# A change to a kernel

A Trainium2 kernel in raw Bass. Each change is traced through the code before it is run; then its result is given, and at the end why.

## The inputs

From the reference program:

~~~python
D_MODEL = 1024
BATCH = 1
SEQ = 256
DEPTH = 2
DEC_BATCH = 8
DEC_SEQ = 1
PAST_LEN = 2048
PAGE_SIZE = 128
HEAD_DIM = 64
D_A = 3 * D_MODEL // 8
D_B = D_MODEL // 4
D_C = D_MODEL - D_A - D_B
N_HEADS_B = D_B // HEAD_DIM
CONV_A = 3
CONV_C = 31
CHUNK = 128
D_IN = 3 * D_A + 2 * D_B + 2 * D_C
D_PLE = 256
D_FF = 11 * D_MODEL // 4
N_EXPERTS = 8
TOP_K = 2
D_EXPERT = 2 * D_MODEL
N_DENSE = (DEPTH + 1) // 2
N_MOE = DEPTH // 2
EPS = 1e-6
kernel_name = 'hybrid_conv_chunkmlp_conformer_decoder_step'
_drawn_inputs = setup_inputs
def setup_inputs(seed: int = 0) -> dict:
    key = jax.random.key(seed)
    ks = iter(jax.random.split(key, 40))
    f32 = jnp.float32
    def nrm(shape, scale):
        return jax.random.normal(next(ks), shape, f32) * scale
    def gain(shape):
        return 1.0 + nrm(shape, 0.05)
    return {
        'x_prompt': nrm((BATCH, SEQ, D_MODEL), 1.0),
        'x_sample': nrm((DEC_BATCH, DEC_SEQ, D_MODEL), 1.0),
        'state_conv_a': nrm((DEPTH, DEC_BATCH, CONV_A - 1, D_A), 1.0),
        'state_conv_c': nrm((DEPTH, DEC_BATCH, CONV_C - 1, D_C), 1.0),
        'p_prompt': nrm((DEPTH, BATCH, SEQ, D_PLE), 1.0),
        'p_sample': nrm((DEPTH, DEC_BATCH, DEC_SEQ, D_PLE), 1.0),
        'g_mix': gain((DEPTH, D_MODEL)),
        'w_in': nrm((DEPTH, D_MODEL, D_IN), D_MODEL ** -0.5),
        'w_conv_a': nrm((DEPTH, CONV_A, D_A), CONV_A ** -0.5),
        'w_s': nrm((DEPTH, N_HEADS_B, CHUNK, CHUNK), CHUNK ** -0.5),
        'b_s': 1.0 + nrm((DEPTH, N_HEADS_B, CHUNK), 0.1),
        'g_ln_b': gain((DEPTH, D_B)),
        'b_ln_b': nrm((DEPTH, D_B), 0.02),
        'w_conv_c': nrm((DEPTH, CONV_C, D_C), CONV_C ** -0.5),
        'b_conv_c': nrm((DEPTH, D_C), 0.02),
        'g_ln_c': gain((DEPTH, D_C)),
        'b_ln_c': nrm((DEPTH, D_C), 0.02),
        'g_out': gain((DEPTH, D_MODEL)),
        'w_o': nrm((DEPTH, D_MODEL, D_MODEL), D_MODEL ** -0.5),
        'g_ffn': gain((DEPTH, D_MODEL)),
        'w_ff_gate': nrm((N_DENSE, D_MODEL, D_FF), D_MODEL ** -0.5),
        'w_ff_up': nrm((N_DENSE, D_MODEL, D_FF), D_MODEL ** -0.5),
        'w_ff_down': nrm((N_DENSE, D_FF, D_MODEL), D_FF ** -0.5),
        'w_router': nrm((N_MOE, D_MODEL, N_EXPERTS), D_MODEL ** -0.5),
        'w_ex_gate': nrm((N_MOE, N_EXPERTS, D_MODEL, D_EXPERT), D_MODEL ** -0.5),
        'w_ex_up': nrm((N_MOE, N_EXPERTS, D_MODEL, D_EXPERT), D_MODEL ** -0.5),
        'w_ex_down': nrm((N_MOE, N_EXPERTS, D_EXPERT, D_MODEL), D_EXPERT ** -0.5),
        'g_ple': gain((DEPTH, D_MODEL)),
        'w_ple_gate': nrm((DEPTH, D_MODEL, D_MODEL), D_MODEL ** -0.5),
        'w_ple_proj': nrm((DEPTH, D_PLE, D_MODEL), D_PLE ** -0.5),
        'g_final': gain((D_MODEL,)),
    }
def setup_inputs(seed=0):
    import zlib
    import numpy as np
    out = dict(_drawn_inputs(seed))
    spreads = {}
    factors = {'b_ln_b': 2.878, 'b_ln_c': 2.879, 'g_ple': 5.619}
    for name, (base, spread) in spreads.items():
        noise = np.random.default_rng([zlib.crc32(name.encode()), seed]).standard_normal(out[name].shape)
        drawn = base * np.exp(spread * noise) if base else spread * noise
        out[name] = __import__('jax').numpy.asarray(drawn.astype(out[name].dtype))
    for name, factor in factors.items():
        out[name] = (out[name] * factor).astype(out[name].dtype)
    return out
~~~

## The kernel

This version passes the check below. Parts that the changes do not touch are left out, as marked.

~~~python
from contextlib import ExitStack
import concourse.bass as bass
from concourse import mybir
F32 = mybir.dt.float32
I32 = mybir.dt.int32
ALU = mybir.AluOpType
ACT = mybir.ActivationFunctionType
AX_X = mybir.AxisListType.X
P = 128
D_MODEL, SEQ, DEPTH, NB = 1024, 256, 2, 8
HEAD = 64
D_A, D_B = 3 * D_MODEL // 8, D_MODEL // 4
D_C = D_MODEL - D_A - D_B
TAPS_A, TAPS_C = 3, 31
D_PLE, D_FF, N_EXP, D_EXP = 256, 11 * D_MODEL // 4, 8, 2 * D_MODEL
EPS = 1e-6
T = SEQ + NB
KD = D_MODEL // P
CA, CB, CC = D_A // P, D_B // P, D_C // P
NHEAD = D_B // HEAD
CHUNKS = SEQ // P
KF, KE, KP = D_FF // P, D_EXP // P, D_PLE // P
TT = CHUNKS + 1
TOKS = [P] * CHUNKS + [NB]
CAP = 96
ROUNDS = -(-T // CAP)
UNITS = ROUNDS * N_EXP
WBLOCKS = 32
RING = 6
PRE_MOE = (2 * (KD * (3 * CA + 2 * CB + 2 * CC) + KP * KD + KD * KD) + 3 * KF * KD + KD * KD) // WBLOCKS
UNIT_SLOTS = 3 * KE * KD // WBLOCKS
GU_SLOTS = 2 * KE * KD // WBLOCKS
TAIL_SLOTS = KD * KD // WBLOCKS
SLOTS = PRE_MOE + N_EXP * UNIT_SLOTS + TAIL_SLOTS
assert UNIT_SLOTS % RING == 0
PAR = {}
_at = 0
for _name, _n in (("g_mix", KD), ("g_ln_b", CB), ("b_ln_b", CB), ("b_conv_c", CC), ("g_ln_c", CC),
                  ("b_ln_c", CC), ("g_out", KD), ("g_ffn", KD), ("g_ple", KD), ("g_final", KD),
                  ("w_conv_a", CA * TAPS_A), ("w_conv_c", CC * TAPS_C), ("b_s", CB * P), ("w00", CB),
                  ("w_sT", NHEAD * P), ("w_router", KD * N_EXP)):
    PAR[_name] = (_at, _n)
    _at += _n
NPAR = _at
NST_A, NST_C = CA * NB * (TAPS_A - 1), CC * NB * (TAPS_C - 1)
N_ZC, N_ZAB = 2 * CC, 3 * CA + 2 * CB
BASE = []
_at = 0
for _l in range(DEPTH):
    _b = {}
    for _name, _n in (("zc", N_ZC), ("zab", N_ZAB), ("pp", KD), ("wo", KD),
                      ("ff", 2 * KF if _l == 0 else 0), ("down", KD if _l == 0 else 0), ("ple", KD)):
        _b[_name] = _at
        _at += _n
    BASE.append(_b)
BANKS = 4
def build(nc, wstream, x_in, p_in, par_in, state_in, y_out, a_prompt, a_sample, c_prompt, c_sample, v_sample):
    with ExitStack() as ctx:
        def sb(name, shape, dt=F32):
            return ctx.enter_context(nc.sbuf_tensor(name, shape, dt))
        def sem(name):
            return ctx.enter_context(nc.semaphore(name))
        ring = sb("ring", [P, RING, WBLOCKS, P])
        h = sb("h", [P, KD, T])
        gh = sb("gh", [P, KD, T])
        sq = sb("sq", [P, KD, T])
# ... lines 67 to 84 left out
        before = sb("before", [P, P])
        ident = sb("ident", [P, P])
        eps = sb("eps", [P, 1])
        iota = sb("iota", [P, CAP])
        lt8 = sb("lt8", [P, N_EXP, N_EXP])
        yn = work[:, 0:KD * T].rearrange("p (c t) -> p c t", t=T)
# ... lines 91 to 95 left out
        _o = TT * D_MODEL
        xg = work[:, _o:_o + KD * CAP].rearrange("p (c t) -> p c t", t=CAP)
        _o += KD * CAP
        hexp = work[:, _o:_o + KE * CAP].rearrange("p (c t) -> p c t", t=CAP)
        cv = sb("cv", [P, CC, T])
        lnb = sb("lnb", [P, CB, T])
        small = sb("small", [P, 2048])
        yT = cv[:, :, :].rearrange("p c t -> p (c t)")[:, 0:KD * CAP].rearrange("p (c t) -> p c t", t=CAP)
        ytok = small[0:CAP, 0:D_MODEL]
        GT = rstd2
        onehot = vtok[:, :, :].rearrange("p j d -> p (j d)")[:, 0:TT * CAP].rearrange("p (j t) -> p j t", t=CAP)
        gated = sb("gated", [P, TT, CAP])
        _s = [D_MODEL]
        def cut(*shape):
            n = 1
            for k in shape:
                n *= k
            v = small[:, _s[0]:_s[0] + n]
            _s[0] += n
            return v if len(shape) == 1 else v.rearrange(
                "p (a b) -> p a b", b=shape[1]) if len(shape) == 2 else v.rearrange(
                "p (a b c) -> p a b c", b=shape[1], c=shape[2])
# ... lines 118 to 125 left out
        top = cut(5, TT)
        place = cut(TT, UNITS + 1)
        member = cut(TT, UNITS + 1)
        weight = cut(TT, UNITS + 1)
        most = cut(1)
        flag = sb("flag", [1, 1], I32)
        assert _s[0] <= 2048
        bank = [ctx.enter_context(nc.psum_tensor(f"bank{i}", [P, 512], F32)) for i in range(8)]
        def col(l, name, i=0):
            o = PAR[name][0] + i
            return par[:, l, o:o + 1]
        def cols(l, name):
            o, n = PAR[name]
            return par[:, l, o:o + n]
        consts = sem("consts_ready")
        loaded = [sem(f"layer_inputs_loaded_{l}") for l in range(DEPTH)]
        x_loaded = sem("x_loaded")
        landed = [sem(f"slot_landed_{i}") for i in range(RING)]
        slots_used = sem("slots_used")
        over_landed = [sem(f"overflow_slot_landed_{i}") for i in range(RING)]
        over_used = sem("overflow_slots_used")
        acc_ready = sem("acc_ready")
        acc_evac = sem("acc_evacuated")
# ... lines 149 to 151 left out
        L = [{n: sem(f"{n}_{l}") for n in (
# ... lines 153 to 156 left out
            "gh_ple", "sq_ple", "ms_ple", "root_ple", "sig_ple", "tails", "w_sT", "y_fin_sq", "y_fin_h")}
            for l in range(DEPTH)]
        F = {n: sem(n) for n in ("ms_fin", "root_fin", "y_fin", "normed", "turned", "ntok", "logits",
                                 "exp_in", "exp_out", "member", "ranks")}
        M = [{n: sem(f"{n}_{k}") for n in (
            "onehot", "gated", "gathered", "xg", "gu_ready", "silu", "gu_free", "gt_turned", "gt", "down",
            "yT", "y_turned", "ytok", "sc_ready", "sc_free")} for k in ("moe", "over")]
        block = ctx.enter_context(nc.Block())
        @block.sync
        def _(sp):
            sp.dma_start(h[:, :, :], x_in).then_inc(x_loaded, 16)
            def layer_inputs(l):
                sp.dma_start(par[:, l, :], par_in[l]).then_inc(loaded[l], 16)
                sp.dma_start(sta[:, l], state_in[l, :, 0:NST_A].rearrange(
                    "p (c b k) -> p c b k", c=CA, b=NB)).then_inc(loaded[l], 16)
                sp.dma_start(stc[:, l], state_in[l, :, NST_A:NST_A + NST_C].rearrange(
                    "p (c b k) -> p c b k", c=CC, b=NB)).then_inc(loaded[l], 16)
                sp.dma_start(pe_in[:, l], p_in[l]).then_inc(loaded[l], 16)
            def load(slot, pos):
                sp.dma_start(ring[:, pos], wstream[slot].rearrange("p (w n) -> p w n", n=P)).then_inc(landed[pos], 16)
            layer_inputs(0)
            for s in range(RING):
                load(s, s)
            layer_inputs(1)
            turns = (PRE_MOE + N_EXP * UNIT_SLOTS) // RING
            with sp.Fori(1, turns) as n:
                for pos in range(RING):
                    sp.wait_ge(slots_used, n * RING + (pos + 1 - RING))
                    sp.dma_start(ring[:, pos], wstream[bass.ds(n * RING + pos, 1)].rearrange(
                        "s p (w n) -> p (s w) n", n=P)).then_inc(landed[pos], 16)
            for s in range(turns * RING, PRE_MOE + N_EXP * UNIT_SLOTS):
                sp.wait_ge(slots_used, s - RING + 1)
                load(s, s % RING)
            sp.wait_ge(flag_ready, 1)
            some = sp.value_load(flag[0:1, 0:1], min_val=0, max_val=1)
            with sp.If(some > 0):
                sp.wait_ge(slots_used, PRE_MOE + N_EXP * UNIT_SLOTS)
                with sp.Fori(0, ROUNDS - 1) as r:
                    with sp.Fori(0, N_EXP) as e:
                        for j in range(UNIT_SLOTS):
                            pos = (PRE_MOE + j) % RING
                            sp.wait_ge(over_used, r * (N_EXP * UNIT_SLOTS) + e * UNIT_SLOTS + (j + 1))
                            sp.dma_start(ring[:, pos], wstream[bass.ds(e * UNIT_SLOTS + (PRE_MOE + j), 1)].rearrange(
                                "s p (w n) -> p (s w) n", n=P)).then_inc(over_landed[pos], 16)
                sp.wait_ge(over_used, (ROUNDS - 1) * N_EXP * UNIT_SLOTS + RING)
            for s in range(SLOTS - TAIL_SLOTS, SLOTS):
                sp.wait_ge(slots_used, s - RING + 1)
                load(s, s % RING)
        @block.gpsimd
        def _(pool):
            for d, t in ones.items():
                pool.memset(t[:, :], 1.0 / d).then_inc(consts, 1)
            pool.memset(eps[:, :], EPS).then_inc(consts, 1)
            pool.memset(ident[:, :], 0.0).then_inc(consts, 1)
            pool.memset(before[:, :], 1.0).then_inc(consts, 1)
            pool.memset(lt8[:, :, :], 1.0).then_inc(consts, 1)
            pool.memset(apad[:, :, 0:TAPS_A - 1], 0.0).then_inc(consts, 1)
            pool.memset(cpad[:, :, 0:TAPS_C - 1], 0.0).then_inc(consts, 1)
            pool.iota(iota[:, :], [[1, CAP]], base=0, channel_multiplier=0,
                      allow_small_or_imprecise_dtypes=True).then_inc(consts, 1)
            n = len(ones) + 7
            pool.wait_ge(consts, n)
            pool.affine_select(out=ident[:, :], in_=ident[:, :], compare_op=ALU.not_equal, fill=1.0,
                               base=0, pattern=[[-1, P]], channel_multiplier=1).then_inc(consts, 1)
            pool.affine_select(out=before[:, :], in_=before[:, :], compare_op=ALU.is_gt, fill=0.0,
                               base=0, pattern=[[1, P]], channel_multiplier=-1).then_inc(consts, 1)
            pool.affine_select(out=lt8[:, :, :], in_=lt8[:, :, :], compare_op=ALU.is_gt, fill=0.0,
                               base=0, pattern=[[1, N_EXP], [-1, N_EXP]], channel_multiplier=0).then_inc(consts, 1)
            for l in range(DEPTH):
                pool.wait_ge(loaded[l], 64)
                v = cols(l, "w_sT").rearrange("p (h t) -> p h t", t=P)
                pool.affine_select(out=v, in_=v, compare_op=ALU.is_ge, fill=0.0, base=0,
                                   pattern=[[0, NHEAD], [1, P]], channel_multiplier=-1).then_inc(L[l]["w_sT"], 1)
            for l in range(DEPTH):
                S = L[l]
                pool.wait_ge(S["glu"], 2 * CC)
                pool.dma_start(c_prompt[l], cpad[:, :, SEQ:SEQ + TAPS_C - 1]).then_inc(stored, 16)
                pool.dma_start(c_sample[l], xc[:, :, :, :]).then_inc(stored, 16)
                pool.wait_ge(S["ln_b"], CB)
                pool.dma_start(v_sample[l], lnb[:, :, SEQ:T]).then_inc(stored, 16)
                pool.wait_ge(S["y_a"], 1)
                pool.dma_start(a_prompt[l], apad[:, :, SEQ:SEQ + TAPS_A - 1]).then_inc(stored, 16)
                pool.dma_start(a_sample[l], xa[:, :, :, :]).then_inc(stored, 16)
                pool.wait_ge(stored, 80 * (l + 1))
                pool.nop().then_inc(S["tails"], 1)
            for c in range(0, KD, 4):
                pool.wait_ge(F["y_fin"], c + 4)
                pool.dma_start(y_out[:, c:c + 4, :], yn[:, c:c + 4, :]).then_inc(stored, 16)
            pool.wait_ge(stored, 16 * (5 * DEPTH + 2))
        def route(pe):
            pe.wait_ge(F["normed"], KD)
            for j in range(TT):
                for half in range(2):
                    b = (2 * j + half) % BANKS
                    if 2 * j + half >= BANKS:
                        pe.wait_ge(F["ntok"], 2 * j + half - BANKS + 1)
                    for c in range(4):
                        k = half * 4 + c
                        mm = pe.transpose(bank[b][0:TOKS[j], c * P:(c + 1) * P], gh[:, k, j * P:j * P + TOKS[j]],
                                          ident[:, :])
                    mm.then_inc(F["turned"], 1)
            wr = cols(1, "w_router").rearrange("p (k e) -> p k e", e=N_EXP)
            for j in range(TT):
                for k in range(KD):
                    mm = pe.matmul(bank[5][0:TOKS[j], j * N_EXP:(j + 1) * N_EXP], gh[:, k, j * P:j * P + TOKS[j]],
                                   wr[:, k, :], start=(k == 0), stop=(k == KD - 1))
            mm.then_inc(F["logits"], 1)
            pe.wait_ge(F["member"], 1)
            for j in range(TT + 1):
                n = TOKS[j] if j < TT else P
                for i in range(min(j, TT - 1) + 1):
                    w = before if i == j else ones[1]
                    mm = pe.matmul(bank[6][0:n, j * N_EXP:(j + 1) * N_EXP], w[0:TOKS[i], 0:n],
                                   member[0:TOKS[i], i, 0:N_EXP], start=(i == 0), stop=(i == min(j, TT - 1)))
            mm.then_inc(F["ranks"], 1)
        def experts(pe, S, units, slot_landed, slot_used, turn, prior):
            def gather():
                for k in range(KD):
                    for j in range(TT):
                        mm = pe.matmul(bank[2 + k // 4][:, (k % 4) * CAP:(k % 4 + 1) * CAP],
                                       ntok[0:TOKS[j], j, k * P:(k + 1) * P], onehot[0:TOKS[j], j, :],
                                       start=(j == 0), stop=(j == TT - 1))
                    if k % 4 == 3:
                        mm.then_inc(S["gathered"], 1)
            def turn_back(u):
                pe.wait_ge(S["yT"], 2 * u + 2)
                for k in range(KD):
                    mm = pe.transpose(bank[2 + k // 4][0:CAP, (k % 4) * P:(k % 4 + 1) * P], yT[:, k, :], ident[:, :])
                    if k % 4 == 3:
                        mm.then_inc(S["y_turned"], 1)
            def add_back(u, ks, last=None):
                for k in ks:
                    if k == 0:
                        pe.wait_ge(S["gt"], u + 1)
                        pe.wait_ge(S["ytok"], 2 * u + 2)
                    pe.wait_ge(S["sc_free"], KD * u + (k + 1))
                    pe.matmul(bank[6 + k % 2][:, 0:T], ytok[:, k * P:(k + 1) * P], GT[0:CAP, :],
                              start=True, stop=True).then_inc(S["sc_ready"], 1)
            pe.wait_ge(S["onehot"], 1)
            gather()
            with pe.Fori(0, units) as u:
                for j in range(UNIT_SLOTS):
                    pos = (PRE_MOE + j) % RING
                    if j < GU_SLOTS:
                        if j == 0:
                            pe.wait_ge(S["xg"], 2 * u + 2)
                        pe.wait_ge(S["gu_free"], GU_SLOTS * u + (j + 1))
                    elif j == GU_SLOTS:
                        pe.wait_ge(S["gu_free"], GU_SLOTS * u + (GU_SLOTS + 2))
                    pe.wait_ge(slot_landed[pos], u * (16 * (UNIT_SLOTS // RING)) + 16 * turn(j))
                    for w in range(WBLOCKS):
                        if j < GU_SLOTS:
                            i, k = divmod(w, KD)
                            mm = pe.matmul(bank[j % 2][:, i * CAP:(i + 1) * CAP], ring[:, pos, w, :], xg[:, k, :],
                                           start=(k == 0), stop=(k == KD - 1))
                        else:
                            d, k = divmod((j - GU_SLOTS) * WBLOCKS + w, KE)
                            mm = pe.matmul(bank[4 + d // 4][:, (d % 4) * CAP:(d % 4 + 1) * CAP], ring[:, pos, w, :],
                                           hexp[:, k, :], start=(k == 0), stop=(k == KE - 1))
                            if k == KE - 1 and d % 4 == 3:
                                mm.then_inc(S["down"], 1)
                        if w == 0:
                            mm.then_inc(slot_used, 1)
                    if j < GU_SLOTS:
                        mm.then_inc(S["gu_ready"], 1)
                    if j == 1:
                        turn_back(u)
                    elif j == 2:
                        add_back(u, range(0, 4))
                    elif j == 3:
                        add_back(u, range(4, 8))
                    elif j == 6:
                        pe.wait_ge(S["sc_free"], KD * u + (KD + 1))
                        for i in range(TT):
                            mm = pe.transpose(bank[6][0:CAP, i * P:i * P + TOKS[i]], gated[0:TOKS[i], i, :],
                                              ident[0:TOKS[i], 0:TOKS[i]])
                        mm.then_inc(S["gt_turned"], 1)
                    elif j == GU_SLOTS - 1:
                        pe.wait_ge(S["onehot"], u + 2)
                        gather()
            turn_back(units)
            add_back(units, range(KD))
        @block.tensor
        def _(pe):
            used = [0]
            def dense_blocks(n_blocks_done, n):
                for b in range(n_blocks_done, n_blocks_done + n):
                    s, w = divmod(b, WBLOCKS)
                    if w == 0:
                        pe.wait_ge(landed[s % RING], 16 * (s // RING + 1))
                    yield ring[:, s % RING, w, :], w == 0 and 0 < s < SLOTS - TAIL_SLOTS
            def project(first_chunk, n_chunks, rhs, k_waits=None):
                for i in range(n_chunks):
                    c = first_chunk + i
                    if c >= BANKS:
                        pe.wait_ge(acc_evac, c - BANKS + 1)
                    for k, (w, tell) in enumerate(dense_blocks(used[0], len(rhs))):
                        if i == 0 and k_waits:
                            pe.wait_ge(*k_waits[k])
                        mm = pe.matmul(bank[c % BANKS][:, 0:T], w, rhs[k], start=(k == 0), stop=(k == len(rhs) - 1))
                        if tell:
                            mm.then_inc(slots_used, 1)
                    mm.then_inc(acc_ready, 1)
                    used[0] += len(rhs)
            def average(out, d, srcs, signal, waits=None):
                for k, s in enumerate(srcs):
                    if waits:
                        pe.wait_ge(waits[0], waits[1] + k)
                    mm = pe.matmul(out[:, 0:T], ones[d][:, :], s, start=(k == 0), stop=(k == len(srcs) - 1))
                mm.then_inc(signal, 1)
            ghs = [gh[:, k, :] for k in range(KD)]
            ghs_mix = [gh_mix[:, k, :] for k in range(KD)]
            pe.wait_ge(consts, len(ones) + 10)
            for l in range(DEPTH):
                S, B = L[l], BASE[l]
                average(bank[4], D_MODEL, [sq[:, k, :] for k in range(KD)], S["ms_mix"], (S["sq_mix"], 1))
                project(B["zc"], N_ZC, ghs_mix, [(S["gh_mix"], k + 1) for k in range(KD)])
                project(B["zab"], 2 * CB, ghs_mix)
                average(bank[5], D_B, [zb[:, c, :] for c in range(CB)], S["mean_b"], (S["gelu"], 1))
                project(B["zab"] + 2 * CB, 2, ghs_mix)
                pe.wait_ge(S["sq_b"], 1)
                average(bank[5], D_B, [sq[:, c, :] for c in range(CB)], S["var_b"])
                project(B["zab"] + 2 * CB + 2, 3 * CA - 2, ghs_mix)
                pe.wait_ge(S["ln_b"], CB)
                for t in range(CHUNKS):
                    for c in range(CB):
                        mm = pe.transpose(bank[5][:, (t * CB + c) * P:(t * CB + c + 1) * P],
                                          lnb[:, c, t * P:(t + 1) * P], ident[:, :])
                mm.then_inc(S["vt"], 1)
                average_c = [cv[:, c, :] for c in range(CC)]
                pe.wait_ge(S["taps"], 1)
                average(bank[4], D_C, average_c, S["mean_c"])
                pe.wait_ge(loaded[l], 64)
                project(B["pp"], 4, [pe_in[:, l, k, :] for k in range(KP)])
                pe.wait_ge(S["vtok"], 1)
                pe.wait_ge(S["w_sT"], 1)
                wsT = cols(l, "w_sT").rearrange("p (h t) -> p h t", t=P)
                for t in range(CHUNKS):
                    for c in range(CB):
                        for j in range(2):
                            mm = pe.matmul(bank[6 + t][:, (c * 2 + j) * P:(c * 2 + j + 1) * P],
                                           vtok[:, t, c * P:(c + 1) * P], wsT[:, 2 * c + j, :], start=True, stop=True)
                mm.then_inc(S["mixed"], 1)
                pe.wait_ge(S["sq_c"], 1)
                average(bank[5], D_C, [sq[:, CB + c, :] for c in range(CC)], S["var_c"])
                project(B["pp"] + 4, KD - 4, [pe_in[:, l, k, :] for k in range(KP)])
                at = 0
                for g, (d, n) in enumerate(((D_A, CA), (D_B, CB), (D_C, CC))):
                    pe.wait_ge(S["ys_sq"], g + 1)
                    average(bank[4 + g], d, [sq[:, at + c, :] for c in range(n)], S["y_ms"])
                    at += n
                project(B["wo"], KD, [yn[:, k, :] for k in range(KD)], [(S["yn"], k + 1) for k in range(KD)])
                average(bank[4], D_MODEL, [sq[:, k, :] for k in range(KD)], S["ms_ffn"], (S["sq_ffn"], 1))
                if l == 0:
                    project(B["ff"], 2 * KF, ghs, [(S["gh_ffn"], k + 1) for k in range(KD)])
                    project(B["down"], KD, [hid[:, k, :] for k in range(KF)], [(S["hid"], k + 1) for k in range(KF)])
                else:
                    route(pe)
                    experts(pe, M[0], N_EXP, landed, slots_used, lambda j: (PRE_MOE + j) // RING + 1, 1)
                    pe.wait_ge(flag_ready, 1)
                    some = pe.value_load(flag[0:1, 0:1], min_val=0, max_val=1)
                    with pe.If(some > 0):
                        experts(pe, M[1], UNITS - N_EXP, over_landed, over_used, lambda j: j // RING + 1, 0)
                    used[0] += N_EXP * UNIT_SLOTS * WBLOCKS
                average(bank[4], D_MODEL, [sq[:, k, :] for k in range(KD)], S["ms_ple"], (S["sq_ple"], 1))
                project(B["ple"], KD, ghs, [(S["gh_ple"], k + 1) for k in range(KD)])
            average(bank[4], D_MODEL, [sq[:, k, :] for k in range(KD)], F["ms_fin"], (L[1]["y_fin_sq"], 1))
        def gu_halves(j):
            return bank[j % 2][:, 0:4 * CAP].rearrange("p (f g t) -> p g f t", g=2, t=CAP)
        sg = sig[:, :, 0:2 * CAP].rearrange("p b (f t) -> p b f t", t=CAP)
        def expert_gates(act, S, units):
            with act.Fori(0, units) as u:
                for j in range(GU_SLOTS):
                    act.wait_ge(S["gu_ready"], GU_SLOTS * u + (j + 1))
                    act.wait_ge(S["gu_free"], GU_SLOTS * u + (j + 1))
                    nc.scalar.activation(sg[:, j % 2], gu_halves(j)[:, 0], ACT.Silu).then_inc(S["silu"], 1)
        @block.scalar
        def _(act):
            def root_of(src, dst, ready, signal):
                act.wait_ge(*ready)
                nc.scalar.activation(dst[:, :], src[:, 0:T], ACT.Sqrt, bias=eps[:, :]).then_inc(signal, 1)
            act.wait_ge(consts, len(ones) + 10)
            act.wait_ge(x_loaded, 16)
            for k in range(KD):
                nc.scalar.activation(sq[:, k, :], h[:, k, :], ACT.Square).then_inc(L[0]["sq_mix"], 1)
            for l in range(DEPTH):
                S, B = L[l], BASE[l]
                root_of(bank[4], root, (S["ms_mix"], 1), S["root_mix"])
                for c in range(CC):
                    act.wait_ge(acc_evac, B["zc"] + 2 * c + 2)
                    nc.scalar.activation(sig[:, c % 2, :], pp[:, 2 * c + 1, :], ACT.Sigmoid).then_inc(S["sigmoid_zc"], 1)
                    if c == 0:
                        continue
                    if c == 1:
                        act.wait_ge(S["glu"], 2)
                for c in range(CB):
                    act.wait_ge(acc_evac, B["zab"] + c + 1)
                    nc.scalar.activation(zb[:, c, :], ycat[:, c, :], ACT.Gelu_apprx_tanh).then_inc(S["gelu"], 1)
                for c in range(CB, 2 * CB):
                    act.wait_ge(acc_evac, B["zab"] + c + 1)
                    nc.scalar.activation(zb[:, c, :], ycat[:, c, :], ACT.Gelu_apprx_tanh).then_inc(S["gelu"], 1)
                act.wait_ge(S["xc_b"], 1)
                nc.scalar.activation(sq[:, 0:CB, :], lnb[:, :, :], ACT.Square).then_inc(S["sq_b"], 1)
                root_of(bank[5], root, (S["var_b"], 1), S["root_b"])
# ... lines 461 to 493 left out
                else:
# ... lines 495 to 499 left out
                    with act.If(some > 0):
                        expert_gates(act, M[1], UNITS - N_EXP)
                    for k in range(KD):
                        act.wait_ge(S["gh_ple"], k + 1)
# ... lines 504 to 516 left out
        def route_tokens(dve, link, S):
# ... lines 518 to 547 left out
            v.tensor_tensor(top[:, 2, :], top[:, 1, :], top[:, 0, :], ALU.subtract).then_inc(F["exp_in"], 1)
            for r in range(ROUNDS + 1):
                n = min(N_EXP, UNITS + 1 - r * N_EXP)
                i = v.tensor_tensor(member[:, :, r * N_EXP:r * N_EXP + n], first[:, :, 0:n], second[:, :, 0:n], ALU.add)
            i.then_inc(F["member"], 1)
# ... lines 553 to 558 left out
            link(v.tensor_tensor(second, second, top[:, 1, :].unsqueeze(2).to_broadcast(full), ALU.mult))
            for r in range(ROUNDS + 1):
                n = min(N_EXP, UNITS + 1 - r * N_EXP)
                i = v.tensor_tensor(weight[:, :, r * N_EXP:r * N_EXP + n], first[:, :, 0:n], second[:, :, 0:n], ALU.add)
            link(i)
            dve.wait_ge(F["ranks"], 1)
            link(v.memset(place, 0.0))
            for r in range(ROUNDS + 1):
                n = min(N_EXP, UNITS + 1 - r * N_EXP)
                for j in range(TT):
                    v.tensor_scalar(place[0:TOKS[j], j, r * N_EXP:r * N_EXP + n],
                                    bank[6][0:TOKS[j], j * N_EXP:j * N_EXP + n], float(r * CAP), None, ALU.subtract)
            link(v.tensor_reduce(most[0:1, :], bank[6][0:1, TT * N_EXP:(TT + 1) * N_EXP], AX_X, ALU.max))
            v.tensor_scalar(flag[0:1, 0:1], most[0:1, :], float(CAP), None, ALU.is_gt).then_inc(flag_ready, 1)
            dve.wait_ge(flag_ready, 1)
        def expert_rows(dve, S, units, first_unit):
            v = nc.vector
            def one_hot(u, what, out):
                for j in range(TT):
                    n = TOKS[j]
                    i = v.tensor_scalar(out[0:n, j, :], iota[0:n, :], place[0:n, j, bass.ds(u, 1)],
                                        what[0:n, j, bass.ds(u, 1)], ALU.is_equal, ALU.mult)
                return i
            def sums(u, ks):
                for k in ks:
                    dve.wait_ge(S["sc_ready"], KD * u + (k + 1))
                    v.tensor_tensor(h[:, k, :], h[:, k, :], bank[6 + k % 2][:, 0:T], ALU.add).then_inc(S["sc_free"], 1)
            def rows_out(u):
                for half in range(2):
                    dve.wait_ge(S["y_turned"], 2 * u + (half + 1))
                    v.tensor_copy(ytok[:, half * 512:(half + 1) * 512], bank[2 + half][0:CAP, :]).then_inc(S["ytok"], 1)
            def rows_in(u):
                for half in range(2):
                    dve.wait_ge(S["gathered"], 2 * u + (half + 1))
                    v.tensor_copy(xg[:, half * 4:half * 4 + 4, :].rearrange("p c t -> p (c t)"),
                                  bank[2 + half][:, 0:4 * CAP]).then_inc(S["xg"], 1)
            for half in range(2):
                v.memset(yT[:, half * 4:half * 4 + 4, :], 0.0).then_inc(S["yT"], 1)
            v.memset(GT[0:CAP, :], 0.0).then_inc(S["gt"], 1)
            one_hot(first_unit, member, onehot).then_inc(S["onehot"], 1)
            dve.wait_ge(S["gt"], 1)
            for i in range(2):
                dve.nop().then_inc(S["gu_free"], 1)
                dve.nop().then_inc(S["sc_free"], 1)
            if first_unit:
                for i in range(RING):
                    dve.nop().then_inc(over_used, 1)
            rows_in(0)
            with dve.Fori(0, units) as u:
                one_hot(u + (first_unit + 1), member, onehot).then_inc(S["onehot"], 1)
                one_hot(u + first_unit, weight, gated).then_inc(S["gated"], 1)
                for j in range(GU_SLOTS):
                    dve.wait_ge(S["silu"], GU_SLOTS * u + (j + 1))
                    v.tensor_tensor(hexp[:, 2 * j:2 * j + 2, :], sg[:, j % 2], gu_halves(j)[:, 1], ALU.mult).then_inc(
                        S["gu_free"], 1)
                    if j == 1:
                        rows_out(u)
                    elif j == 2:
                        sums(u, range(0, 4))
                    elif j == 3:
                        sums(u, range(4, 8))
                    elif j == 6:
                        dve.wait_ge(S["gt_turned"], u + 1)
                        v.tensor_copy(GT[0:CAP, :], bank[6][0:CAP, 0:T]).then_inc(S["gt"], 1)
                rows_in(u + 1)
                for half in range(2):
                    dve.wait_ge(S["down"], 2 * u + (half + 1))
                    v.tensor_copy(yT[:, half * 4:half * 4 + 4, :].rearrange("p c t -> p (c t)"),
                                  bank[4 + half][:, 0:4 * CAP]).then_inc(S["yT"], 1)
            rows_out(units)
            sums(units, range(KD))
        @block.vector
        def _(dve):
            steps = [0]
            def link(ins):
                steps[0] += 1
                ins.then_inc(dve_step, 1)
                dve.wait_ge(dve_step, steps[0])
            def tick(ins):
                steps[0] += 1
                ins.then_inc(dve_step, 1)
                return steps[0]
            def gain(l, name, k, signal, dst=gh):
                nc.vector.tensor_scalar(dst[:, k, :], h[:, k, :], col(l, name, k), None, ALU.mult).then_inc(signal, 1)
            def reciprocal_root(ready, dst=rstd):
                dve.wait_ge(*ready)
                link(nc.vector.reciprocal(dst[:, :], root[:, :]))
            def evacuate(chunk, dst, scale=rstd):
                dve.wait_ge(acc_ready, chunk + 1)
                nc.vector.tensor_tensor(dst, bank[chunk % BANKS][:, 0:T], scale[:, :], ALU.mult).then_inc(acc_evac, 1)
            def add_to_h(chunk, k):
                dve.wait_ge(acc_ready, chunk + 1)
                nc.vector.tensor_tensor(h[:, k, :], h[:, k, :], bank[chunk % BANKS][:, 0:T], ALU.add).then_inc(acc_evac, 1)
                dve.wait_ge(acc_evac, chunk + 1)
            dve.wait_ge(consts, len(ones) + 10)
            dve.wait_ge(x_loaded, 16)
            dve.wait_ge(loaded[0], 64)
            for k in range(KD):
                gain(0, "g_mix", k, L[0]["gh_mix"], gh_mix)
            for l in range(DEPTH):
                S, B = L[l], BASE[l]
                dve.wait_ge(loaded[l], 64)
                if l:
                    dve.wait_ge(L[l - 1]["tails"], 1)
                nc.vector.tensor_copy(xa[:, :, :, 0:TAPS_A - 1], sta[:, l])
                link(nc.vector.tensor_copy(xc[:, :, :, 0:TAPS_C - 1], stc[:, l]))
                reciprocal_root((S["root_mix"], 1))
                wc = cols(l, "w_conv_c").rearrange("p (c k) -> p c k", k=TAPS_C)
                for c in range(CC):
                    evacuate(B["zc"] + 2 * c, pp[:, 2 * c, :])
                    evacuate(B["zc"] + 2 * c + 1, pp[:, 2 * c + 1, :])
                    dve.wait_ge(S["sigmoid_zc"], c + 1)
                    dve.wait_ge(acc_evac, B["zc"] + 2 * c + 1)
# ... lines 672 to 699 left out
                def some_taps(n):
                    for _ in range(n):
                        next(taps, None)
# ... lines 703 to 767 left out
                                                bs[:, c, 0:1], ALU.mult, ALU.add)
                link(i)
                dve.wait_ge(S["gelu"], 2 * CB)
                nc.vector.tensor_tensor(ycat[:, CA:CA + CB, :], ycat[:, CA:CA + CB, :], zb[:, CB:2 * CB, :],
                                        ALU.mult).then_inc(S["y_b"], 1)
                for k in range(4, KD):
                    dve.wait_ge(acc_ready, B["pp"] + k + 1)
                    nc.vector.tensor_copy(pp[:, k, :], bank[(B["pp"] + k) % BANKS][:, 0:T]).then_inc(acc_evac, 1)
                dve.wait_ge(S["y_b"], 1)
                dve.wait_ge(S["y_c"], CC)
                at = 0
                for g, n in enumerate((CA, CB, CC)):
                    reciprocal_root((S["y_root"], g + 1))
                    for c in range(at, at + n):
                        nc.vector.scalar_tensor_tensor(yn[:, c, :], ycat[:, c, :], col(l, "g_out", c), rstd[:, :],
                                                       ALU.mult, ALU.mult).then_inc(S["yn"], 1)
                    at += n
                for k in range(KD):
                    add_to_h(B["wo"] + k, k)
                    gain(l, "g_ffn", k, S["gh_ffn"])
                reciprocal_root((S["root_ffn"], 1))
                if l == 0:
                    for f in range(KF):
                        if f >= 2:
                            dve.wait_ge(S["silu"], f - 1)
                        evacuate(B["ff"] + 2 * f, up[:, f % 2, :])
                        evacuate(B["ff"] + 2 * f + 1, hid[:, f, :])
                        dve.wait_ge(acc_evac, B["ff"] + 2 * f + 2)
                        dve.wait_ge(S["silu"], f + 1)
                        nc.vector.tensor_tensor(hid[:, f, :], hid[:, f, :], sig[:, f % 2, :], ALU.mult).then_inc(
                            S["hid"], 1)
                    for k in range(KD):
                        add_to_h(B["down"] + k, k)
                        gain(l, "g_ple", k, S["gh_ple"])
                else:
                    route_tokens(dve, link, S)
                    expert_rows(dve, M[0], N_EXP, 0)
                    dve.wait_ge(flag_ready, 1)
                    some = dve.value_load(flag[0:1, 0:1], min_val=0, max_val=1)
                    with dve.If(some > 0):
                        expert_rows(dve, M[1], UNITS - N_EXP, N_EXP)
                    dve.wait_ge(M[0]["sc_free"], KD * (N_EXP + 1) + 2)
                    for k in range(KD):
                        gain(l, "g_ple", k, S["gh_ple"])
                reciprocal_root((S["root_ple"], 1))
                for k in range(KD):
                    if k >= 2:
                        dve.wait_ge(S["sig_ple"], k - 1)
                    evacuate(B["ple"] + k, up[:, k % 2, :])
                    dve.wait_ge(S["sig_ple"], k + 1)
                    link(nc.vector.tensor_tensor(pp[:, k, :], pp[:, k, :], sig[:, k % 2, :], ALU.mult))
                    if l + 1 < DEPTH:
                        link(nc.vector.tensor_tensor(h[:, k, :], h[:, k, :], pp[:, k, :], ALU.add))
                        gain(l + 1, "g_mix", k, L[l + 1]["gh_mix"], gh_mix)
                    else:
                        nc.vector.tensor_tensor(h[:, k, :], h[:, k, :], pp[:, k, :], ALU.add).then_inc(S["y_fin_h"], 1)
            reciprocal_root((F["root_fin"], 1))
            dve.wait_ge(L[DEPTH - 1]["y_fin_h"], KD)
            for k in range(KD):
                nc.vector.scalar_tensor_tensor(yn[:, k, :], h[:, k, :], col(0, "g_final", k), rstd[:, :], ALU.mult,
                                               ALU.mult).then_inc(F["y_fin"], 1)
def _blocks(w, order=None):
    import numpy as np
    k, n = w.shape
    b = w.reshape(k // P, P, n // P, P).transpose(2, 0, 1, 3)
    if order is not None:
        b = b[np.asarray(order)]
    return b.reshape(-1, P, P)
def _features(a):
    import numpy as np
    lead = a.shape[:-1]
    b = a.reshape(*lead, a.shape[-1] // P, P)
    return np.moveaxis(np.moveaxis(b, -1, 0), -1, 1)
def kernel(**inputs):
    import numpy as np
    import concourse.bacc as _bacc
    from concourse.bass_utils import run_bass_kernel_spmd as _run
    a = {k: np.asarray(v) for k, v in inputs.items()}
    ca = list(range(CA))
    o_gc, o_xa, o_b, o_c = CA, 2 * CA, 3 * CA, 3 * CA + 2 * CB
    in_order = [o_c + CC * j + c for c in range(CC) for j in range(2)]
    in_order += [o_b + CB + c for c in range(CB)] + [o_b + c for c in range(CB)]
    in_order += [o for c in ca for o in (o_gc + c, o_xa + c)] + ca
    def gate_up(g, u):
        b = np.stack([_blocks(g).reshape(-1, KD, P, P), _blocks(u).reshape(-1, KD, P, P)], axis=1)
        return b.reshape(-1, P, P)
# ... lines 854 to 866 left out
    def tokens(prompt, sample):
        return _features(np.concatenate([prompt.reshape(SEQ, -1), sample.reshape(NB, -1)]))
# ... lines 869 to 894 left out
    aps = [nc.dram_tensor(n, v.shape, F32, kind="ExternalInput").ap() for n, v in arrays.items()]
    aps += [nc.dram_tensor(n, s, F32, kind="ExternalOutput").ap() for n, s in outs.items()]
    build(nc, *aps)
    r = _run(nc, [arrays], core_ids=[0]).results[0]
    def rows(v, lead):
        v = np.moveaxis(np.moveaxis(v, 1, -1), 0, -1)
        return np.ascontiguousarray(v.reshape(*lead, -1))
# ... lines 902 to 908 left out
~~~

## The check

Each version is built for the chip and then run in the instruction-level simulator with its race detector on. The run must end, and the outputs must be finite and agree with the reference within bounds. A version can fail by a data race, a semaphore race, a deadlock, NaN or inf, wrong values, a read of memory that it has not written, or a refusal by the build. The simulator fills memory that was never written with NaN and refuses most reads of bytes that still belong to an earlier tile. The race detector takes semaphore waits and drains, with what follows from them, as order. Queue order serves between TensorE's matmuls and transposes, except in the row-tile case below; on another engine it does not order a compute instruction's write after an earlier compute instruction's read, whatever the distance. It also counts as data races, when nothing orders them, two engines on one PSUM bank and 32-partition quadrant, reads included; two matmuls from different row tiles of one tiling mode into one bank and quadrant; and two Pool instructions in which different Q7 cores both read or both write the same 16 partitions, the cores being counted from each operand's start partition. A wait on an engine's compute instruction covers its earlier compute instructions. Most reads of SBUF or PSUM bytes last written under another tensor's name are refused, padding included.

## Change 1, to the kernel above

~~~diff
--- before.py
+++ after.py
@@ -22,7 +22,7 @@
 KF, KE, KP = D_FF // P, D_EXP // P, D_PLE // P
 TT = CHUNKS + 1
 TOKS = [P] * CHUNKS + [NB]
-CAP = 96
+CAP = 72
 ROUNDS = -(-T // CAP)
 UNITS = ROUNDS * N_EXP
 WBLOCKS = 32
@@ -195,10 +195,10 @@
                     with sp.Fori(0, N_EXP) as e:
                         for j in range(UNIT_SLOTS):
                             pos = (PRE_MOE + j) % RING
-                            sp.wait_ge(over_used, r * (N_EXP * UNIT_SLOTS) + e * UNIT_SLOTS + (j + 1))
+                            sp.wait_ge(over_used, r * (N_EXP * UNIT_SLOTS) + e * UNIT_SLOTS + (j + 2))
                             sp.dma_start(ring[:, pos], wstream[bass.ds(e * UNIT_SLOTS + (PRE_MOE + j), 1)].rearrange(
                                 "s p (w n) -> p (s w) n", n=P)).then_inc(over_landed[pos], 16)
-                sp.wait_ge(over_used, (ROUNDS - 1) * N_EXP * UNIT_SLOTS + RING)
+                sp.wait_ge(over_used, (ROUNDS - 1) * N_EXP * UNIT_SLOTS + RING + 1)
             for s in range(SLOTS - TAIL_SLOTS, SLOTS):
                 sp.wait_ge(slots_used, s - RING + 1)
                 load(s, s % RING)
@@ -269,7 +269,7 @@
                     mm = pe.matmul(bank[6][0:n, j * N_EXP:(j + 1) * N_EXP], w[0:TOKS[i], 0:n],
                                    member[0:TOKS[i], i, 0:N_EXP], start=(i == 0), stop=(i == min(j, TT - 1)))
             mm.then_inc(F["ranks"], 1)
-        def experts(pe, S, units, slot_landed, slot_used, turn, prior):
+        def experts(pe, S, units, slot_landed, slot_used, turn):
             def gather():
                 for k in range(KD):
                     for j in range(TT):
@@ -278,10 +278,12 @@
                                        start=(j == 0), stop=(j == TT - 1))
                     if k % 4 == 3:
                         mm.then_inc(S["gathered"], 1)
-            def turn_back(u):
+            def turn_back(u, tell=False):
                 pe.wait_ge(S["yT"], 2 * u + 2)
                 for k in range(KD):
                     mm = pe.transpose(bank[2 + k // 4][0:CAP, (k % 4) * P:(k % 4 + 1) * P], yT[:, k, :], ident[:, :])
+                    if k == 0 and tell:
+                        mm.then_inc(slot_used, 1)
                     if k % 4 == 3:
                         mm.then_inc(S["y_turned"], 1)
             def add_back(u, ks, last=None):
@@ -334,7 +336,7 @@
                     elif j == GU_SLOTS - 1:
                         pe.wait_ge(S["onehot"], u + 2)
                         gather()
-            turn_back(units)
+            turn_back(units, tell=True)
             add_back(units, range(KD))
         @block.tensor
         def _(pe):
@@ -412,11 +414,11 @@
                     project(B["down"], KD, [hid[:, k, :] for k in range(KF)], [(S["hid"], k + 1) for k in range(KF)])
                 else:
                     route(pe)
-                    experts(pe, M[0], N_EXP, landed, slots_used, lambda j: (PRE_MOE + j) // RING + 1, 1)
+                    experts(pe, M[0], N_EXP, landed, slots_used, lambda j: (PRE_MOE + j) // RING + 1)
                     pe.wait_ge(flag_ready, 1)
                     some = pe.value_load(flag[0:1, 0:1], min_val=0, max_val=1)
                     with pe.If(some > 0):
-                        experts(pe, M[1], UNITS - N_EXP, over_landed, over_used, lambda j: j // RING + 1, 0)
+                        experts(pe, M[1], UNITS - N_EXP, over_landed, over_used, lambda j: j // RING + 1)
                     used[0] += N_EXP * UNIT_SLOTS * WBLOCKS
                 average(bank[4], D_MODEL, [sq[:, k, :] for k in range(KD)], S["ms_ple"], (S["sq_ple"], 1))
                 project(B["ple"], KD, ghs, [(S["gh_ple"], k + 1) for k in range(KD)])
~~~

### Trace

1. The hunks in order.
 - `CAP` goes from 96 to 72. Sizes of `iota`, `xg`, `hexp`, `yT`, `ytok`, `onehot`, `gated`, `GT` rows, `sg`, `ROUNDS`, `UNITS`, `place`, `member`, `weight` follow.
 - The SP overflow loop waits for `(j + 2)` in place of `(j + 1)` on `over_used`.
 - The closing wait on `over_used` gains `+ 1`.
 - `experts` loses the parameter `prior`.
 - `turn_back` gains `tell`, which puts an increment of `slot_used` on the k = 0 transpose.
 - The final call is `turn_back(units, tell=True)`.
 - Both calls of `experts` drop their last argument.

2. Constants. CA, CB, CC are 3, 2, 3, so `PRE_MOE` = (2·(152+16+64) + 528 + 64)/32 = 1056/32 = 33. `UNIT_SLOTS` = 12, `GU_SLOTS` = 8, `TAIL_SLOTS` = 2, `SLOTS` = 131. `ROUNDS` = ceil(264/72) = 4 (was 3) and `UNITS` = 32 (was 24). The overflow pass has 24 units, 288 slots.

3. Shapes. `yT` takes 576 of 792 columns of `cv`. `onehot` takes 216. `sg` cuts 144 of `sig`'s 264 columns. Gather and down use 288 of a bank's 512 columns. The back transposes write 72 partitions by 128 columns, the add-back matmul contracts 72 rows of `ytok` and `GT`, and every operand still starts at partition 0. `gated` transposes put 264 columns in bank 6. All legal and all smaller than before. `xg` and `hexp` are cut from `work` with lower ends.

4. `small`. `place`, `member`, `weight` grow from 75 to 99 columns each, 72 columns (288 bytes) in all. Some cuts are left out, so the total cannot be formed; `assert _s[0] <= 2048` guards it. The printed ones give 1024 + 15 + 297 + 1 = 1337, leaving 711 for the unseen ones. The growth is small.

5. Do the fills cover 33 columns? `range(ROUNDS + 1)` gives r = 0..4 with n = 8, 8, 8, 8, min(8, 33−32) = 1. Column 32 is read by `one_hot(u + (first_unit + 1), ...)` at u = 23: index 32, in bounds. Its place is rank − 288, negative for every rank below 264, so its one-hot is zero, and that `xg` is never used. Four rounds of 72 rows hold 288 ≥ 264 tokens, so no assignment is lost.

6. Is the overflow branch now reached? The flag is `most > CAP`. In the old code SP's `sp.wait_ge(slots_used, PRE_MOE + N_EXP * UNIT_SLOTS)` needs 129. Dense slots 1..32 give 32 and expert slots 96, in total 128; tail slots give none. A taken branch would have hung, so the passing run had no expert above 96. The mean load is 264·2/8 = 66, so a count above 72 is likely but not certain. Both outcomes need tracing.

7. Not taken. `slots_used` ends at 129 with the tell. Tail slot 129 waits for 124, slot 130 for 125: slot 123 at position 3 and slot 124 at position 4 are finished by then. `landed[3]` receives slots 3, 9, ..., 129, 22 loads, and PE waits for 16·22. The extra increment comes after every such threshold and from the same engine, so no wait changes its meaning.

8. Taken, SP entry. The wait for 129 is met by the first transpose of `turn_back(8, tell=True)`. It follows the last matmul of slot 128, and the Trainium skill (TensorE page) says matmuls complete in program order. The whole ring is therefore read before the first overflow load.

9. Taken, `over_used`. DVE adds 6 by nops; PE adds one at each slot's first matmul. Load g waits for g + 2.
 - g = 0..4 need 2..6: met by nops.
 - g = 5 needs 7: slot 0 must start, which needs only load 0. No cycle.
 - g = 6 reuses slot 0's place and needs 8 = 6 + slots 0 and 1 started. Slot 0 is finished. The old 7 would have allowed an overwrite while slot 0 was being read.
 - g = 150 needs 152 = 6 + 146, so slot 145 has started and slot 144 is finished.
 - g = 287 needs 289 = 6 + 283, so slot 282 has started and slot 281 is finished.
 - The closing wait is 288 + 6 + 1 = 295, reached by the tell after the last slot.

10. Could DVE and PE increments of `over_used` swap? PE's first overflow matmul waits on `S["xg"]` ≥ 2, incremented by `rows_in(0)`, which stands after the six nops. PE increments cannot mix with them. `slots_used` has PE alone. Closed.

11. Landing counts. Position is (3 + j) % 6; `over_landed` at j = 0 needs 16, at j = 6 needs 32, and each unit adds 32. SP issues two loads per position per unit, so the thresholds match. Two loads into one position are separated by PE's landed wait and its later increments.

12. Handover from M[0] to M[1]. DVE's final `rows_out(8)` waits for `y_turned`, so PE has read `yT` before the memset. `sums(8, ...)` waits for the last `sc_ready`, so `GT` and `ytok` have been read. PE's new gather into banks 2 and 3 waits for M[1] `onehot`, which follows DVE's copies out of those banks. Banks 0 and 1 and `sg` are covered through `xg` ≥ 2, since DVE's products came after ACT's silus. Banks 4 and 5 were copied before that too. `gated` was read before `gt_turned`, which DVE waited for.

13. Inside M[1] the M[0] protocol repeats with fresh semaphores. `gu_free` starts at 2, so j = 0, 1 proceed; `sc_free` starts at 2, so k = 0, 1 proceed. At u = 23 PE waits for `onehot` ≥ 25, and DVE supplies 1 + 24. `turn_back(24)` waits for `yT` ≥ 50 = 2 + 48. Balanced.

14. Leaving the branch. DVE waits only for `M[0]["sc_free"]` ≥ 74, already met. Are M[1]'s final adds into `h` finished before `gain(l, "g_ple", k, ...)` reads them? The k = 7 add follows `sc_ready` ≥ 200, and PE sent that after `sc_free` ≥ 200 = 2 + 192 + 6, so adds 0..5 are complete. Adds 6 and 7 have no wait.

15. Between add 6 and gain 6 stand add 7 and gains 0..5; between add 7 and gain 7 stand seven gains. The Trainium skill's VectorE page says DRAIN alone does not make a same-engine read-after-write safe, yet that one intervening DVE op removed the stale read. The values are therefore sound. The check excludes queue order outright only for a write after a read; how it takes a read this far behind its write is not stated. This stays a real risk of a data race on `h[:, 6]` and `h[:, 7]`.

16. Other engines after the branch: ACT waits for `gh_ple` and PE for `gh_ple` and `sq_ple`. Those gains stand after every M[1] DVE instruction, and a wait covers earlier ones. SP's tail loads follow 295. Closed.

17. Weighing. The counts are right on both paths, and the overflow hang and ring overwrite are gone. The riskiest access is the read of `h` by gains 6 and 7 after a taken branch, with six or more vector instructions in between but no wait of its own. Next to it is the ring reload, closed by `(j + 2)`. The forecast is a pass with considerable doubt, a data race being the alternative.

Verdict before the run: it passes the check (chance of passing: 57 in 100).

### Result

The version failed with a data race.

~~~text
RaceCondition: Single-core race (core 0)
READ(h) without proper synchronization with prior op WRITE(h) which is DVE instruction #1565, but this READ is only synchronized with DVE instructions through #1564.
Prior Instruction I-5148 : DVE TensorTensor wait:S[sc_ready_over]>=199 out=[dt.float32@h_set+1584:[[2112, 128], [1, 264]]] in=[dt.float32@h_set+1584:[[2112, 128], [1, 264]], dt.float32@bank6_set:[[512, 128], [1, 264]]] op=AluOpType.add  update:S[sc_free_over]++1
Current Instruction I-5160 : DVE TensorScalarPtr out=[dt.float32@gh_set+1584:[[2112, 128], [1, 264]]] in=[dt.float32@h_set+1584:[[2112, 128], [1, 264]], dt.float32@par_set+1032:[[1978, 128], [1, 1]]] op0=AluOpType.mult reverse0=False op1=AluOpType.bypass reverse1=False apply_transpose=False is_tensor_scalar_addr=False is_scalar_tensor_tensor=False is_tensor_tensor_scan=False negate_second_output=False  update:S[gh_ple_1]++1
~~~

## Trying a fix

Steps 14 and 15 found this fault: DVE #1565, waiting for `sc_ready_over` >= 199, is add 6 into `h`, and the read at `h_set+1584` is gain 6, covered only through #1564. The repair must supply a completion wait, which only the taken branch needs.

~~~diff
--- before.py
+++ after.py
@@ -809,4 +809,5 @@
                     with dve.If(some > 0):
                         expert_rows(dve, M[1], UNITS - N_EXP, N_EXP)
+                        dve.wait_ge(M[1]["sc_free"], KD * (UNITS - N_EXP + 1) + 2)
                     dve.wait_ge(M[0]["sc_free"], KD * (N_EXP + 1) + 2)
                     for k in range(KD):
~~~

`sc_free_over` receives 2 nops, 24 · 8 adds and 8 closing adds, 202 in all, and the new wait asks for 8 · 25 + 2 = 202. It therefore covers adds 6 and 7 and cannot hang, since PE needs nothing after the branch to send the last products. It is skipped when the branch is. The remaining doubt is a fault later in the run, such as the tail reload or a left-out line, that the race hid. Chance of passing: 88 in 100.

The patched version passed the check.

The pass confirms that the missing wait was the fault and that no later one was hidden; the patched version was not run on a chip. The patch cures the fault and keeps all of the change. It holds the gains back until add 7 is complete, in the taken branch only. The same wait could stand at the end of `expert_rows`, counted with `units`.

## Why change 1 failed

The deciding rule comes from the check and the message: on VectorE a read after a write needs a wait or a drain that covers the write; the seven instructions between the two here did not serve. The Trainium skill's VectorE page also asks for one, but measured that one intervening DVE op removes the stale read. Seven stand here, so a chip would likely be unharmed (not run).

Before the change the branch was not taken, so the wait for 74 on `M[0]["sc_free"]` covered every add into `h`.

The trace in hindsight. Steps 14 and 15 reached the exact pair and the exact count, then step 15 left it open: "how it takes a read this far behind its write is not stated". It settled the values by chip timing and kept the data race as a risk, though the check names semaphore waits and drains as order and lets queue order serve between TensorE instructions.

The printed code pointed the same way. `add_to_h` ends with `dve.wait_ge(acc_evac, chunk + 1)` before its gain, `link` waits after each step, and the M[0] fence stands before these very gains although just as many vector instructions lie between. Step 14 saw that this fence was "already met" and so gave nothing for M[1].

Step 6 called the taken branch likely, and the run took it. Step 17 ranked the race as the alternative where it should have been the forecast. The counts of steps 7 to 11 stand on recount.

To carry over. When a change makes a second pass of a shared routine run for the first time, check that a wait or a drain after it covers that pass's own last write; a count of the first pass's semaphore does not. For this detector, intervening VectorE instructions do not replace that wait or drain.
